# A change to a kernel

A Trainium2 kernel in raw Bass. Each change is traced through the code before it is run; then its result is given, and at the end why.

## The inputs

From the reference program:

~~~python
D_MODEL = 1024
BATCH = 1
SEQ = 512
DEPTH = 2
N_MIXERS = 2
N_META = 16
EXPAND = 2
E_POOL = EXPAND * D_MODEL
POOL_WINDOWS = (2, 4, 8, 16)
N_POOL_GROUPS = len(POOL_WINDOWS)
POOL_GROUP_DIM = E_POOL // N_POOL_GROUPS
E_HGRN = EXPAND * D_MODEL
HGRN_HEAD_DIM = 128
N_HGRN_HEADS = E_HGRN // HGRN_HEAD_DIM
CHUNK = 64
PAD_FRONT = (-N_META) % CHUNK
N_POOL_LAYERS = (DEPTH + 1) // 2
N_HGRN_LAYERS = DEPTH // 2
EPS = 1e-6
N_Q_HEADS = 8
N_KV_HEADS = 2
HEAD_DIM = 64
ATTN_WIDTH = N_Q_HEADS * HEAD_DIM
KV_WIDTH = N_KV_HEADS * HEAD_DIM
WINDOW = 128
ATTN_BLOCK = 128
GMLP_GROUPS = 4
GMLP_GROUP_DIM = 128
GMLP_WIDTH = GMLP_GROUPS * GMLP_GROUP_DIM
CHUNK_2 = 128
SPLITS = (ATTN_WIDTH, KV_WIDTH, KV_WIDTH, ATTN_WIDTH,
          GMLP_WIDTH, GMLP_WIDTH, GMLP_WIDTH, D_MODEL, D_MODEL)
IN_WIDTH = sum(SPLITS)
ALPHA = (2 * DEPTH) ** 0.25
BETA = (8 * DEPTH) ** -0.25
LN_EPS = 1e-5
_drawn_inputs = setup_inputs
def setup_inputs(seed=0):
    out = dict(first_inputs(seed))
    for name, value in second_inputs(seed + 1).items():
        if name != "x":
            out[name + "_2"] = value
    return out
def setup_inputs(seed=0):
    import zlib
    import numpy as np
    out = dict(_drawn_inputs(seed))
    spreads = {}
    factors = {'b_in_2': 8.0,
     'attn_sinks_2': 200.0,
     'gmlp_ln_g_2': 53.878,
     'gmlp_ln_b_2': 50.789,
     'w_spatial_2': 3.029,
     'b_spatial_2': 53.983,
     'b_out_2': 2.807,
     'w_branch_attn_2': 4.01}
    for name, (base, spread) in spreads.items():
        noise = np.random.default_rng([zlib.crc32(name.encode()), seed]).standard_normal(out[name].shape)
        drawn = base * np.exp(spread * noise) if base else spread * noise
        out[name] = __import__('jax').numpy.asarray(drawn.astype(out[name].dtype))
    for name, factor in factors.items():
        out[name] = (out[name] * factor).astype(out[name].dtype)
    return out
~~~

## The kernel

This version passes the check below. Parts that the changes do not touch are left out, as marked.

~~~python
from contextlib import ExitStack
import concourse.bass as bass
from concourse import mybir
F32 = mybir.dt.float32
F32R = mybir.dt.float32r
I32 = mybir.dt.int32
ALU = mybir.AluOpType
ACT = mybir.ActivationFunctionType
AX_X = mybir.AxisListType.X
P = 128
D = 1024
KT = D // P
META = 16
SEQ = 512
T = META + SEQ
TH = T // 2
NG = 4
GT = 4
E = 2048
NH = E // P
CH = SEQ // P
LEVELS = 7
MASKED = 5
EPS = 1e-6
LN_EPS = 1e-5
DEPTH = 2
IN2 = 4864
HD = 64
ATT_SCALE = HD ** -0.5
SLOPES = [2.0 ** -(n + 1) for n in range(8)]
ALPHA = (2 * DEPTH) ** 0.25
RAW = 2
PIECES = 4
AHEAD = 3
CREDIT = 2
# ... lines 36 to 39 left out
def plan_a():
    units = []
    for gg in range(2):
        m = 14 * gg
        units += [(gg, "v", n, "k8", m + n, 0) for n in range(4)]
        units += [(gg, "gate", n, "k8", m + 4 + n, 0) for n in range(4)]
        units += [(gg, "grp", n, "k4", m + 8 + n // 2, n % 2) for n in range(4)]
        units += [(gg, "out", n, "k4", m + 10 + n // 2, n % 2) for n in range(8)]
    return units
def plan_c():
    units, m, u = [], 0, 0
    def add(stage, first, count, kind):
        nonlocal m, u
        for n in range(count):
            half = n % 2 if kind == "k4" else 0
            units.append((stage, first + n, kind, m, half, u))
            m += {"k8": 1, "k4": n % 2, "vg": 4}[kind]
            u += 2 if kind == "vg" else 1
# ... lines 58 to 67 left out
A_PLAN = plan_a()
C_PLAN, WO_PIECE, WO_UNIT = plan_c()
WO_PIECES = 8
C_PIECES, C_UNITS = WO_PIECE + WO_PIECES, WO_UNIT + 2
A_ITERS, A_PIECES, A_UNITS = 2, 28, len(A_PLAN)
PAIR_UNITS = [("f", 0), ("f", 1), ("q", 0), ("q", 1), ("i", 0), ("i", 1), ("g", 0), ("g", 1)]
OUT_UNITS = 8
WO_LIN = WO_UNIT + 2
C_STEPS = WO_LIN + WO_PIECES
PA, UA = 0, KT
PB, UB = PA + A_ITERS * A_PIECES, UA + A_ITERS * A_UNITS
B_PIECES, B_STEPS = 20, 24
PC, UC = PB + NG * B_PIECES, UB + NG * B_STEPS
U7, P7 = UB + 8 + 24 * (NG - 2) + 16, PB + 8 + 20 * (NG - 2) + 16
PO2, PO3 = P7 + 8, P7 + 12
LC = U7 + 8 + 8
AC = (U7 + 8) // 2 + 1
def program(nc, a, out):
    with ExitStack() as ctx:
        def sb(name, shape, dt=F32, where=ctx):
            return where.enter_context(nc.sbuf_tensor(name, shape, dt))
        def sem(name):
            return ctx.enter_context(nc.semaphore(name))
        acc = [ctx.enter_context(nc.psum_tensor(f"acc{s}", [P, 2, 512], F32)) for s in range(2)]
        aux = ctx.enter_context(nc.psum_tensor("aux", [P, 2, 512], F32))
        aux2 = ctx.enter_context(nc.psum_tensor("aux2", [P, 2, 512], F32))
# ... lines 94 to 135 left out
        with ExitStack() as in_b:
            fb, kb, qb, ib, gb = [], [], [], [], []
            for p in range(2):
                for bufs, name, w in ((fb, "fb", T), (kb, "kb", T), (qb, "qb", SEQ), (ib, "ib", T),
                                      (gb, "gb", SEQ)):
                    bufs.append([sb(f"{name}{p}{x}", [P, w], where=in_b) for x in range(2)])
# ... lines 142 to 159 left out
            om = sb("om", [P, 32], where=in_b)
            masks = sb("masks", [P, P + 64 * MASKED], I32, where=in_b)
        in_c = ExitStack()
        xr = sb("xr", [P, CH, D], where=in_c)
# ... lines 164 to 204 left out
        def tokens_only(x):
            return x[:, :, :].rearrange("p k t -> p (k t)")[:, 0:KT * SEQ].rearrange("p (k t) -> p k t", k=KT)
# ... lines 207 to 255 left out
        def wait_apart(eng, name, *waits):
            for s, v in waits:
                eng.wait_ge(s, v)
            eng.sem_inc(passed[name], 1)
        def raw_view(kind, m):
            slot, q = raw[(m // 2) % RAW], m % 2
            if kind == "vg":
                return slot[:, 1024 * q:1024 * (q + 1)].rearrange("p (k n) -> p k n", k=2)
            w = 128 if kind == "k8" else 256
            return slot[:, :].rearrange("p (k n) -> p k n", n=2 * w)[:, :, q * w:(q + 1) * w]
        def piece(bufs, kind, m):
            return bufs[m % PIECES][:, :].rearrange("p (k n) -> p k n", k={"k8": 8, "k4": 4, "vg": 2}[kind])
        def split_hi(act, kind, m, landed, freed):
            act.wait_ge(raw_landed[(m // 2) % RAW], landed)
            if freed is not None:
                act.wait_ge(lin_done, freed)
            act.activation(piece(whi, kind, m), raw_view(kind, m), ACT.Copy).then_inc(hi_ready, 1)
        def split_lo(dve, kind, m, before):
            dve.wait_ge(hi_ready, before + m + 1)
            dve.tensor_tensor(piece(wlo, kind, m), raw_view(kind, m), piece(whi, kind, m),
                              ALU.subtract).then_inc(lo_ready, 1)
        def products(pe, dst, stat, mov, first, last):
            pe.matmul(dst, stat[0], mov[0], start=first, stop=False)
            pe.matmul(dst, stat[0], mov[1], start=False, stop=False)
            return pe.matmul(dst, stat[1], mov[0], start=False, stop=last)
        def unit(pe, slot, kind, m, half, K, rhs, tokens, k_wait=None, mid=None):
            hi, lo = piece(whi, kind, m), piece(wlo, kind, m)
            cols = slice(128 * half, 128 * half + 128)
            parts = [(0, 0 if rhs is of_xc else META, SEQ)] if tokens == SEQ else [(0, 0, TH), (1, TH, TH)]
            for n, (bank, t0, w) in enumerate(parts):
# ... lines 286 to 295 left out
        def of_x(k, t0, w):
            return xhi[:, k, t0:t0 + w], xlo[:, k, t0:t0 + w]
        def acc_all(slot):
            return acc[slot][:, :, 0:TH]
        def halves(ap):
            return ap.rearrange("p (b t) -> p b t", b=2)
        def weighted_hi(act, v, k, wcol):
            act.activation(xhi[:, k, :], h[:, k, :], ACT.Copy, scale=vec1[:, wcol + k:wcol + k + 1])\
               .then_inc(xhi_ready, 1)
        def weighted_lo(dve, v, k, wcol):
            dve.wait_ge(xhi_ready, 8 * v + k + 1)
            dve.scalar_tensor_tensor(out=xlo[:, k, :], in0=h[:, k, :], scalar=vec1[:, wcol + k:wcol + k + 1],
                                     in1=xhi[:, k, :], op0=ALU.mult, op1=ALU.subtract).then_inc(xlo_ready, 1)
        def square(act, v, k, t0):
            if k >= 2:
                act.wait_ge(sq_used, 8 * v + k - 1)
            act.activation(sq[k % 2][:, 0:T - t0], h[:, k, t0:T], ACT.Square).then_inc(sq_ready, 1)
        def root(act, v, tokens):
            act.wait_ge(ms_ready, 2 * v + 2)
            act.activation(rstd[:, 0:tokens], rstd[:, 0:tokens], ACT.Sqrt).then_inc(rstd_ready, 1)
        def weighted_inverse(dve, v):
            dve.wait_ge(sq_used, 8 * v + 8)
            inverse_vector(dve, v, aux[:, :, 0:TH], halves(rstd[:, :]), EPS, T)
        def norm_tensor(pe, v, tokens, tiles=range(KT)):
            parts = [(1, 0, SEQ)] if tokens == SEQ else [(0, 0, TH), (1, TH, TH)]
            for k in tiles:
                pe.wait_ge(sq_ready, 8 * v + k + 1)
                for bank, t0, w in parts:
                    mm = pe.matmul(aux[:, bank, 0:w], ones_d[:, :], sq[k % 2][:, t0:t0 + w],
                                   start=(k == 0), stop=(k == KT - 1))
                mm.then_inc(sq_used, 1)
        def inverse_vector(dve, v, src, dst, eps, tokens):
            dve.tensor_scalar(dst, src, eps, None, ALU.add).then_inc(ms_ready, 1)
            dve.wait_ge(ms_ready, 2 * v + 1)
            dve.reciprocal(rstd[:, 0:tokens], rstd[:, 0:tokens]).then_inc(ms_ready, 1)
            dve.wait_ge(rstd_ready, v + 1)
        def x_wait(pe, v):
            return lambda k: pe.wait_ge(xlo_ready, 8 * v + k + 1)
        def q_after(pair, level, x):
            return pair * 2 * (LEVELS + 1) + 2 * level + x + 1
        def k_after(pair, level, x, blocks=False):
            return pair * 4 * LEVELS + 4 * (level - 1) + 2 * x + (2 if blocks else 1)
        def at_level(x, par, m):
            whole = fb[par][x] if m == 1 else tb[x][m]
            n_meta = META // m if m <= META else 0
            n_all = n_meta + SEQ // m
            seq = whole[:, n_meta:n_all].rearrange("p (b two) -> p b two", two=2)
            both = whole[:, 0:n_all].rearrange("p (b two) -> p b two", two=2) if m < META else seq
            return both, seq
        def second_halves(ap, m):
            return ap.rearrange("p (b two m) -> p b two m", two=2, m=m)[:, :, 1, :]
        def first_halves(ap, m):
            return ap.rearrange("p (b two m) -> p b two m", two=2, m=m)[:, :, 0, :]
        def unmasked(level):
            return [(c, n) for c in range(CH) for n in range(64 >> (level - 1))] if level > MASKED else []
        def mask_of(level):
            if level == 0:
                return masks[:, None, 0:P].to_broadcast([P, CH, P])
            m = 2 ** (level - 1)
            cols = masks[:, P + 64 * (level - 1):P + 64 * level].rearrange("p (b m) -> p b m", m=m)
            return cols[:, None, :, :].to_broadcast([P, CH, 64 // m, m])
        STEPS = 6 + LEVELS
        STEP_AT = {s + (1 if s < LEVELS + 5 else 2): s for s in range(STEPS)}
        def b_tensor_step(pe, s, pair, par, z=None):
            for x in range(2):
                big, small = aux2[:, x, :], aux[:, x, :]
                if s == 0:
                    pe.wait_ge(on_ready, 1 + 2 * pair)
                    pe.wait_ge(zb_ready, 1 + 2 * pair)
                    for c in range(CH):
                        pe.transpose(big[:, P * c:P * c + P],
                                     ib[par][x][:, META + P * c:META + P * c + P], ident[:, :])
                    pe.transpose(small[0:META, 0:P], ib[par][x][:, 0:META], ident[:, :]).then_inc(vt_full, 1)
                elif s <= LEVELS + 1:
                    level = s - 1
                    if level == 0:
                        pe.wait_ge(k_ready, 1 + 2 * pair + x + 1)
                        pe.wait_ge(qg_ready, 2 + 4 * pair + x + 1)
                        pe.wait_ge(vt_ready, 4 * pair + 2 * x + 2)
                    else:
                        pe.wait_ge(q_step, q_after(pair, level - 1, x))
                        if level > 1:
                            pe.wait_ge(k_step, k_after(pair, level - 1, x))
                        pe.wait_ge(sc_done, 16 * pair + 2 * (level - 1) + x + 1)
                    m = 2 ** (level - 1) if level else None
                    for c, n in unmasked(level):
                        s0, t0 = P * c + 2 * m * n, P * c + 2 * m * n + m
                        mm = pe.matmul(small[2 * m * n:2 * m * n + m, m * c:m * c + m],
                                       kb[par][x][:, META + s0:META + s0 + m], qb[par][x][:, t0:t0 + m],
                                       start=True, stop=True)
                    for c in range(CH if level <= MASKED else 0):
                        keys = kb[par][x][:, META + P * c:META + P * c + P]
                        q = qb[par][x][:, P * c:P * c + P]
                        if level == 0:
                            dst = small[:, P * c:P * c + P]
                        else:
                            q = second_halves(q, m)
                            dst = small[:, 64 * c:64 * c + 64].rearrange("p (b m) -> p b m", m=m)
                        mm = pe.matmul(dst, keys, q, start=True, stop=True)
                    mm.then_inc(sc_full, 1)
                elif s == LEVELS + 2:
                    pe.wait_ge(k_step, k_after(pair, LEVELS, x))
                    pe.wait_ge(sc_done, 16 * pair + 14 + x + 1)
                    for c in range(CH - 1):
                        pe.transpose(big[:, P * c:P * c + P],
                                     kb[par][x][:, META + P * c:META + P * c + P], ident[:, :])
                    pe.transpose(big[0:META, 3 * P:4 * P], kb[par][x][:, 0:META], ident[:, :])\
                      .then_inc(kt_full, 1)
                elif s == LEVELS + 3:
                    pe.wait_ge(kt_ready, 4 * pair + 2 * x + 2)
                    pe.wait_ge(sc_done, 16 * pair + 14 + x + 1)
                    pe.matmul(small[:, 0:P], ktm[x][:, :], vtm[x][:, :], start=True, stop=True)
                    for c in range(CH - 1):
                        mm = pe.matmul(small[:, P * (c + 1):P * (c + 2)], kt[x][:, c, :], vt[x][:, c, :],
                                       start=True, stop=True)
                    mm.then_inc(kv_full, 1)
                elif s == LEVELS + 4:
                    pe.wait_ge(st_ready, 8 * pair + 4 * x + 4)
                    pe.wait_ge(q_step, q_after(pair, LEVELS, x))
                    for c in range(CH):
                        pe.matmul(big[:, P * c:P * c + P], ab[x][:, c, :], vt[x][:, c, :], start=True,
                                  stop=False)
                        mm = pe.matmul(big[:, P * c:P * c + P], qb[par][x][:, P * c:P * c + P],
                                       st[x][:, c, :], start=False, stop=True)
                    mm.then_inc(o_full, 1)
                else:
                    pe.wait_ge(on_ready, 1 + 2 * pair + x + 1)
                    for c in range(CH):
                        mm = pe.transpose(small[:, P * c:P * c + P], xn[x][:, P * c:P * c + P], ident[:, :])
                    mm.then_inc(ot_turned, 1)
        def b_vector_step(dve, s, pair, par, z=(zhib, zlob)):
            if 1 <= s <= LEVELS + 1:
                level = s - 1
                for x in range(2):
                    dve.wait_ge(sc_full, 16 * pair + 2 * level + x + 1)
                    q = qb[par][x][:, :]
                    if level == 0:
                        dve.tensor_tensor(q, q, fb[par][x][:, META:T], ALU.mult).then_inc(q_step, 1)
                        dve.copy_predicated(ab[x][:, :, :], mask_of(0),
                                            aux[:, x, :].rearrange("p (c t) -> p c t", c=CH))\
                           .then_inc(sc_done, 1)
                        continue
                    dve.wait_ge(sc_done, 16 * pair + 2 * (level - 1) + x + 1)
                    dve.wait_ge(q_step, q_after(pair, level - 1, x))
                    if level > 1:
                        dve.wait_ge(k_step, k_after(pair, level - 1, x, True))
                    m = 2 ** (level - 1)
                    nb = 64 // m
                    blocks = at_level(x, par, m)[1][:, :, 0]
                    dve.tensor_tensor(second_halves(q, m), second_halves(q, m),
                                      blocks.unsqueeze(2).to_broadcast([P, CH * nb, m]), ALU.mult)\
                       .then_inc(q_step, 1)
                    if level > MASKED:
                        for n in range(64 // m):
                            rows = slice(2 * m * n, 2 * m * n + m)
                            done = dve.tensor_copy(ab[x][rows, :, 2 * m * n + m:2 * m * (n + 1)],
                                                   aux[rows, x, 0:m * CH].rearrange("p (c t) -> p c t", c=CH))
                        done.then_inc(sc_done, 1)
                        continue
                    dst = ab[x][:, :, :].rearrange("p c (b two m) -> p c b two m", two=2, m=m)[:, :, :, 1, :]
                    dve.copy_predicated(dst, mask_of(level),
                                        aux[:, x, 0:256].rearrange("p (c b m) -> p c b m", c=CH, m=m))\
                       .then_inc(sc_done, 1)
            elif s == LEVELS + 3:
                for x in range(2):
                    if x == 0:
                        dve.wait_ge(k_step, k_after(pair, LEVELS, 1, True))
                    dve.wait_ge(kv_full, 2 * pair + x + 1)
                    dve.tensor_copy(st[x][:, 0, :], aux[:, x, 0:P]).then_inc(st_ready, 1)
                    for c in range(CH - 1):
                        dve.wait_ge(st_ready, 8 * pair + 4 * x + c + 1)
                        dve.scalar_tensor_tensor(out=st[x][:, c + 1, :], in0=st[x][:, c, :],
                                                 scalar=tb[x][128][:, c:c + 1],
                                                 in1=aux[:, x, P * (c + 1):P * (c + 2)],
                                                 op0=ALU.mult, op1=ALU.add).then_inc(st_ready, 1)
            elif s == LEVELS + 4:
# ... lines 472 to 476 left out
            elif s == LEVELS + 5:
                for x in range(2):
                    dve.wait_ge(ot_turned, 2 * pair + x + 1)
                    dve.wait_ge(qg_ready, 2 + 4 * pair + 2 + x + 1)
                    dve.scalar_tensor_tensor(out=og[x][:, :], in0=aux[:, x, :],
                                             scalar=vec1[:, bass.ds(ONW + 2 * pair + x, 1)],
                                             in1=gb[par][x][:, :], op0=ALU.mult, op1=ALU.mult)\
# ... lines 484 to 489 left out
        def b_scalar_step(act, s, pair, par, z=(zhib, zlob)):
            if s == 0:
                for x in range(2):
                    act.wait_ge(vt_full, 2 * pair + x + 1)
                    act.activation(vt[x][:, :, :], aux2[:, x, :].rearrange("p (c d) -> p c d", c=CH),
                                   ACT.Copy).then_inc(vt_ready, 1)
                    act.activation(vtm[x][:, :], aux[0:META, x, 0:P], ACT.Copy).then_inc(vt_ready, 1)
            elif s == LEVELS + 2:
                for x in range(2):
# ... lines 499 to 522 left out
        def pair_units(i, part):
            if part == "first":
                return 0, UB, PB
            if part == "last":
                return 2 * NG - 1, U7, P7
            k = 0 if part == "odd" else 1
            return 2 * i + 1 + k, UB + 8 + 8 * k + B_STEPS * i, PB + 8 + 8 * k + B_PIECES * i
        def pair_half(part, i):
            if part == "first":
                return UB // 2
            if part == "last":
                return U7 // 2
            return UB // 2 + (4 if part == "odd" else 8) + (B_STEPS // 2) * i
        def c_base(i):
            return LC + C_STEPS * i
        ATT = [(p, b) for p in range(4) for b in range(CH)]
        STEP_OF = {}
        FREED = {}
# ... lines 541 to 554 left out
        C_KIND = {m: "vg" for m in range(WO_PIECE, C_PIECES)}
# ... lines 556 to 558 left out
        def c_done(i, u):
            return AC + (C_UNITS // 2) * i + u // 2 + 1
# ... lines 561 to 580 left out
        C_ORDER = c_slots()
        def freed_c(M):
            i, m = divmod(M - PIECES, C_PIECES)
            return c_base(i) + FREED[m] if M >= PIECES else c_base(0) - PIECES + M + 1
        def of_xc(k, t0, w):
            return xch[:, k, t0:t0 + w], xcl[:, k, t0:t0 + w]
        GA_PIECES = next(e[3] for e in C_PLAN if e[0] == "ga") + AHEAD - 1
        block = ctx.enter_context(nc.Block())
        def load_chunk(sp, n, slot, src, kind, value):
            wait_apart(sp, "sp", (lo_ready, value))
            w = 256 if kind == "k8" else 512
            sp.dma_start(raw[slot][:, :].rearrange("p (k n) -> p k n", n=w), src)\
              .then_inc(raw_landed[slot], 16)
# ... lines 594 to 603 left out
        def _(sp):
            def const(dst, src):
                sp.dma_start(dst, src).then_inc(const_landed, 16)
# ... lines 607 to 625 left out
            def load_pair(i, part):
                pair, _, before = pair_units(i, part)
                for n, col in enumerate((E, 0, 2 * E, 3 * E)):
                    load_chunk(sp, n, n % 2, w_in_b[:, :, bass.ds(col + 256 * pair, 256)], "k8",
                               before + 2 * n - 2 + CREDIT)
            def load_out_b(g, before):
                for n in range(2):
                    load_chunk(sp, n, n % 2, w_out_b[:, bass.ds(GT * g, GT), 512 * n:512 * n + 512], "k4",
                               before + 2 * n - 2 + CREDIT)
# ... lines 635 to 651 left out
            for i in range(DEPTH):
# ... lines 653 to 669 left out
                for n, (kind, src) in enumerate(chunks):
                    N = C_PIECES // 2 * i + n
# ... lines 672 to 682 left out
        def _(pool):
# ... lines 684 to 689 left out
            with pool.Fori(0, NG) as i:
                for par in range(2):
                    pair = 2 * i + par
                    for level in range(1, LEVELS + 1):
                        for x in range(2):
# ... lines 695 to 699 left out
                            n = both.shape[1]
                            k = kb[par][x][:, 0 if m < META else META:T]
                            pool.tensor_tensor(first_halves(k, m), first_halves(k, m),
                                               both[:, :, 1].unsqueeze(2).to_broadcast([P, n, m]), ALU.mult)\
# ... lines 704 to 725 left out
        def _(pe):
# ... lines 727 to 741 left out
            with pe.Fori(0, A_ITERS) as i:
                for u, (gg, stage, n, kind, m, half) in enumerate(A_PLAN):
                    G = 2 * i + gg
# ... lines 745 to 755 left out
            def b_pair(i, part, process):
                pair, u0, p0 = pair_units(i, part)
                slot = 0
                def side():
                    nonlocal slot
                    if process is not None and slot in STEP_AT:
                        b_tensor_step(pe, STEP_AT[slot], *process)
                    slot += 1
                for j, (what, x) in enumerate(PAIR_UNITS):
                    pe.wait_ge(acc_done[x], pair_half(part, i) + j // 2)
                    pe.wait_ge(lo_ready, p0 + j + 1 + CREDIT)
                    unit(pe, x, "k8", j, 0, KT, of_x, T if what in "fi" else SEQ,
                         x_wait(pe, 1) if part == "first" and j == 0 else None, side)
                    side()
                    if part == "first" and j == 0:
                        norm_tensor(pe, 1, T)
            def b_out(g, u0h, p0):
                z = lambda k, t0, w: (zhib[:, k, :], zlob[:, k, :])
                for n in range(OUT_UNITS):
                    pe.wait_ge(acc_done[n % 2], u0h + n // 2)
                    pe.wait_ge(lo_ready, p0 + n // 2 + 1 + CREDIT)
                    unit(pe, n % 2, "k4", n // 2, n % 2, GT, z, SEQ,
                         (lambda k: pe.wait_ge(zblo_ready, 4 * g + k + 1)) if n == 0 else None)
# ... lines 779 to 820 left out
            BEFORE = [(2, 0), (2, 1), (3, 0), (3, 1), (0, 0), (0, 1), (1, 0), (1, 1)]
# ... lines 822 to 828 left out
            def turn(b, c):
                pe.wait_ge(x_ready, 4 * b + c + 1)
                pe.wait_ge(xtlo_ready, 4 * b + c)
                dst = aux2 if b else aux
                for k in range(KT):
                    mm = pe.transpose(dst[:, k // 4, P * (k % 4):P * (k % 4) + P],
                                      xr[:, c, P * k:P * k + P], ident[:, :])
                mm.then_inc(xt_full, 1)
# ... lines 837 to 848 left out
            def att_tensor(i, s):
                base = 16 * i
                if s < len(ATT):
# ... lines 852 to 857 left out
                    lo = 0 if b else P
                    pe.matmul(aux[:, 0, :].rearrange("p (x k) -> p x k", x=2)[:, :, lo:],
                              qc[:, p, P * b:P * b + P], kc[p // 2][:, :, P * (b - 1) + lo:P * (b + 1)],
                              start=True, stop=True).then_inc(asc_full, 1)
# ... lines 862 to 883 left out
            def side_tensor(i, what, n):
# ... lines 885 to 898 left out
                else:
                    pe.wait_ge(vn_step, 8 * i + 8)
                    pe.wait_ge(yg_step, 1 + 12 * i + max(3 * n - 2, 0))
                    for c in range(CH):
                        mm = pe.matmul(aux[:, 1, P * c:P * c + P], vn[:, c, P * n:P * n + P], wst[:, n, :],
                                       start=True, stop=True)
                    mm.then_inc(mix_full, 1)
            def q_part(i, u, half):
                M = C_PIECES * i + u
# ... lines 908 to 919 left out
            def wo_first(i):
                for s in range(2):
                    pe.wait_ge(acc_done[s], c_done(i, WO_UNIT + s) - 1)
                for q in range(4):
                    M = C_PIECES * i + WO_PIECE + q
# ... lines 925 to 937 left out
            def wo_second(i, c):
                if c >= 2:
                    pe.wait_ge(y1_ready, 4 * i + c - 1)
                for k in range(KT):
                    M = C_PIECES * i + WO_PIECE + 4 + k // 2
                    hi, lo = piece(whi, "vg", M), piece(wlo, "vg", M)
                    if c == 0 and k % 2 == 0:
                        pe.wait_ge(lo_ready, PC + M + 1 + CREDIT)
                    mm = products(pe, aux[:, c % 2, :],
                                  (mhi[:, k, P * c:P * c + P], mlo[:, k, P * c:P * c + P]),
                                  (hi[:, k % 2, :], lo[:, k % 2, :]), k == 0, k == KT - 1)
# ... lines 949 to 954 left out
            for i in range(DEPTH):
# ... lines 956 to 960 left out
                for (stage, index, kind, m, half, u), q, side in C_ORDER:
                    if stage == "q":
                        continue
                    M = C_PIECES * i + m
# ... lines 965 to 993 left out
        def _(act):
# ... lines 995 to 1008 left out
            def a_split(i, m):
                m += AHEAD
                kinds = (["k8"] * 8 + ["k4"] * 6) * 2 + ["k8"] * AHEAD
                freed = [max(n + 1 for n, e in enumerate(A_PLAN) if e[4] == f) for f in range(A_PIECES)]
                at = freed[m - PIECES] if m >= PIECES else m - PIECES + 1
                split_hi(act, kinds[m], m, 4 * PA + 4 * A_PIECES * i + 16 * (m // 4 + 1),
                         UA + A_UNITS * i + at)
            def u_hi(G, n):
                act.wait_ge(win_step, 1 + 24 * G + 6 * n + 6)
                act.activation(uhi[:, n, :], pu[n % 2][:, :], ACT.Copy).then_inc(uhi_ready, 1)
# ... lines 1019 to 1041 left out
            def b_split(p0, m, kind, freed):
                split_hi(act, kind, m % 4, 4 * p0 + 16 * (m // 4 + 1), freed)
            def b_pair(i, part, process, after):
                pair, u0, p0 = pair_units(i, part)
                par = int(part in ("odd", "last"))
                slot = 0
                def side():
                    nonlocal slot
                    if process is not None and slot in STEP_AT:
                        b_scalar_step(act, STEP_AT[slot], *process)
                    slot += 1
                for j, (what, x) in enumerate(PAIR_UNITS):
                    side()
                    side()
                    if what != "i":
                        act.wait_ge(acc_done[x], pair_half(part, i) + j // 2 + 1)
                    if what == "f":
                        act.wait_ge(qg_ready, 4 * pair + x + 1)
                        act.wait_ge(k_ready, 1 + 2 * pair)
                        act.activation(sgb[x][:, :], snb[x][:, :], ACT.Sigmoid).then_inc(sgb_ready, 1)
                        act.activation(snb[x][:, :], snb[x][:, :], ACT.Sigmoid, scale=-1.0)\
                           .then_inc(snb_ready, 1)
                    elif what == "q":
                        act.wait_ge(f_ready, 2 * pair + x + 1)
                        act.activation(sgb[x][:, 0:SEQ], qb[par][x][:, :], ACT.Sigmoid).then_inc(sgb_ready, 1)
                    elif what == "g":
                        act.wait_ge(qg_ready, 2 + 4 * pair + x + 1)
                        act.activation(sgb[x][:, 0:SEQ], gb[par][x][:, :], ACT.Sigmoid).then_inc(sgb_ready, 1)
                    m = j + AHEAD
                    b_split(p0, m, "k8" if m < 8 else after, u0 + m - 3)
            def b_out_splits(u0, p0, ahead):
                for n in range(1, OUT_UNITS, 2):
                    m = n // 2 + AHEAD
                    if m < 4 or ahead:
                        act.wait_ge(lin_done, u0 + n + 1)
                        freed = u0 if m == 3 else u0 + 2 * (m - 3)
                        b_split(p0, m, "k4" if m < 4 else "k8", freed)
# ... lines 1079 to 1098 left out
            def c_split_hi(m):
                split_hi(act, C_KIND[m % C_PIECES], m, 4 * PC + 16 * (m // 4 + 1), freed_c(m))
            def turned_hi(b, c):
                act.wait_ge(xt_full, 4 * b + c + 1)
                src = aux2 if b else aux
                act.activation(xch[:, :, P * c:P * c + P],
                               src[:, :, :].rearrange("p j (k t) -> p (j k) t", t=P), ACT.Copy)\
                   .then_inc(xthi_ready, 1)
            def deviation(b, c):
                act.wait_ge(ln_ready, 8 * b + 2 * c + 2)
                act.activation(lnst[:, c, 15:16], lnst[:, c, 15:16], ACT.Sqrt).then_inc(std_ready, 1)
            def squares(c):
                if c < 2:
                    act.wait_ge(bo_full, c + 1)
                    src, dst = acc[c][:, :, :], junk.rearrange("p (j n) -> p j n", j=2)
                else:
                    act.wait_ge(hrow_ready, c - 1)
                    src, dst = xr[:, c, :], junk
                act.activation(dst, src, ACT.Square, accum_out=lnst[:, c, 12:13]).then_inc(ss_ready, 1)
# ... lines 1118 to 1132 left out
            def att_scalar(i, s):
                base = 16 * i
                if s < len(ATT):
                    p, b = ATT[s]
                    lo, z = (0 if b else P), s % 2
                    act.wait_ge(arow, 4 * (base + s) + 4)
                    for x in range(2):
                        act.activation(pr[z][:, x, lo:], sc[z][:, x, lo:], ACT.Exp,
                                       bias=sm[z][:, 2, x:x + 1], accum_out=sm[z][:, 4, x:x + 1])\
                           .then_inc(aexp, 1)
                    act.activation(sm[z][:, 5, :], sm[z][:, 3, :], ACT.Exp).then_inc(aexp, 1)
            def att_scalar_turned(i, s):
                if 1 <= s <= len(ATT):
                    b = ATT[s - 1][1]
                    act.wait_ge(apt_full, 16 * i + s)
                    z, first = (s - 1) % 2, (0 if b else 1)
                    act.activation(pt[z][:, :, :].rearrange("p (x k) q -> p x k q", x=2)[:, :, first:, :],
                                   aux2[:, 0, :].rearrange("p (x k q) -> p x k q", x=2, k=2)[:, :, first:, :],
                                   ACT.Copy).then_inc(apt_ready, 1)
                if s >= 2 and ATT[s - 2][1] == CH - 1:
                    p = ATT[s - 2][0]
                    act.wait_ge(ya_ready, 1 + 4 * i + p + 1)
                    act.activation(yah[:, p, :], sq[p % 2][:, 0:SEQ], ACT.Copy).then_inc(yahi_ready, 1)
            for i in range(DEPTH):
                def bias(col):
                    return vec2[:, NIN2 * i + col:NIN2 * i + col + 1]
                act.wait_ge(lin_done, c_base(i))
                act.dma_start(brow, a["b_out_2"][i:i + 1, :].to_broadcast([P, D])).then_inc(brow_landed, 16)
                def rows(dst, src):
                    act.dma_start(dst, src).then_inc(lc_landed, 16)
                def row(name, w):
                    return a[name][i:i + 1, :].to_broadcast([P, w])
                rows(ws, a["w_spatial_2"].rearrange("l g t s -> t (l g) s")[:, 4 * i:4 * i + 4, :])
                rows(bvg[:, :], a["b_in_2"][i:i + 1, P * COL2["vg"]:P * COL2["vg"] + 512]
                     .to_broadcast([P, 512]))
                rows(gvg[:, :], row("gmlp_ln_g_2", 512))
                rows(bevg[:, :], row("gmlp_ln_b_2", 512))
                rows(bsp[:, :, :].rearrange("p g t -> p (g t)"),
                     a["b_spatial_2"].rearrange("l g t -> l (g t)")[i:i + 1, :].to_broadcast([P, 512]))
                rows(sinks[:, :], row("attn_sinks_2", 8))
                for (stage, index, kind, m, half, u), q, side in C_ORDER:
                    slot, n = u % 2, index % 4
# ... lines 1175 to 1226 left out
                    M = m + q + AHEAD
# ... lines 1228 to 1233 left out
                if i < DEPTH - 1:
                    M = C_PIECES * (i + 1)
# ... lines 1236 to 1251 left out
        def _(dve):
# ... lines 1253 to 1292 left out
            def u_lo(G, n):
                dve.wait_ge(uhi_ready, 4 * G + n + 1)
                dve.tensor_tensor(ulo[:, n, :], pu[n % 2][:, :], uhi[:, n, :], ALU.subtract)\
                   .then_inc(ulo_ready, 1)
            def silu_a(G, n):
                dve.wait_ge(siga_ready, 4 * G + n + 1)
                dve.tensor_tensor(ga[:, n, :], ga[:, n, :], sga[n % 2][:, :], ALU.mult).then_inc(ga_ready, 1)
            A_KINDS = (["k8"] * 8 + ["k4"] * 6) * 2 + ["k8"] * AHEAD
# ... lines 1301 to 1308 left out
                        if n == 0:
                            dve.wait_ge(pads_ready, 4)
                        dve.wait_ge(win_step, 1 + w0 - 6 * min(n, 1))
                        dve.tensor_tensor(halves(v[:, META:META + T]), acc_all(slot), halves(rstd[:, :]),
                                          ALU.mult).then_inc(acc_done[slot], 1)
                        dve.wait_ge(acc_done[slot], done)
                        def coef(j):
                            return pool_c[:, bass.ds(G, 1), j:j + 1].rearrange("p g c -> p (g c)")
                        def shifted(buf, by):
                            return buf[:, META - by:META - by + T]
                        if n:
                            dve.wait_ge(win_step, 1 + w0)
                        dve.tensor_tensor(shifted(spad[0], 0), shifted(v, 1), shifted(v, 0), ALU.add)\
                           .then_inc(win_step, 1)
                        for j, by in enumerate((2, 4, 8)):
                            dve.wait_ge(win_step, 1 + w0 + j + 1)
                            src, dst = spad[j % 2], spad[1 - j % 2]
                            dve.scalar_tensor_tensor(out=shifted(dst, 0), in0=shifted(src, by), scalar=coef(j),
                                                     in1=shifted(src, 0), op0=ALU.mult, op1=ALU.add)\
                               .then_inc(win_step, 1)
                        dve.wait_ge(win_step, 1 + w0 + 4)
                        dve.tensor_tensor(spad[1][:, META:2 * META], spad[1][:, META:2 * META],
                                          pool_c[:, bass.ds(G, 1), 4:20].rearrange("p g c -> p (g c)"),
                                          ALU.mult).then_inc(win_step, 1)
                        dve.wait_ge(win_step, 1 + w0 + 5)
                        if n >= 2:
                            dve.wait_ge(ulo_ready, 4 * G + n - 1)
                        dve.scalar_tensor_tensor(out=pu[slot][:, :], in0=shifted(spad[1], 0), scalar=coef(3),
                                                 in1=shifted(v, 0), op0=ALU.mult, op1=ALU.subtract)\
                           .then_inc(win_step, 1)
                    elif stage == "gate":
                        dve.tensor_tensor(halves(ga[:, n, :]), acc_all(slot), halves(rstd[:, :]),
                                          ALU.mult).then_inc(acc_done[slot], 1)
                        if n:
                            silu_a(G, n - 1)
                    elif stage == "grp":
                        if n == 0:
                            silu_a(G, GT - 1)
                        dve.wait_ge(ga_ready, 4 * G + n + 1)
                        if n >= 2:
                            dve.wait_ge(zalo_ready, 4 * G + n - 1)
                        dve.scalar_tensor_tensor(out=halves(pz[slot][:, :]), in0=acc_all(slot),
                                                 scalar=vec1[:, bass.ds(PSC + GT * G + n, 1)],
                                                 in1=halves(ga[:, n, :]), op0=ALU.mult, op1=ALU.mult)\
                           .then_inc(acc_done[slot], 1)
                    else:
                        dve.wait_ge(lin_done, UA + A_UNITS * i + u + 1)
                        dve.tensor_tensor(halves(h[:, n, :]), acc_all(slot), halves(h[:, n, :]), ALU.add)\
                           .then_inc(acc_done[slot], 1)
                    if stage == "v" and n or stage == "gate" and n == 0:
                        u_lo(G, (n - 1) % 4)
                    if stage == "grp":
                        dve.wait_ge(zahi_ready, 4 * G + n + 1)
                        dve.tensor_tensor(zloa[:, n, :], pz[slot][:, :], zhia[:, n, :], ALU.subtract)\
                           .then_inc(zalo_ready, 1)
                    if kind == "k8" or half == 1:
                        split_lo(dve, A_KINDS[m + AHEAD], m + AHEAD, PA + A_PIECES * i)
            for k in range(KT):
                weighted_lo(dve, 1, k, NW1)
            weighted_inverse(dve, 1)
            def b_pair(i, part, process, after):
                pair, u0, p0 = pair_units(i, part)
                par = int(part in ("odd", "last"))
                slot = 0
                def side():
                    nonlocal slot
                    if process is not None and slot in STEP_AT:
                        b_vector_step(dve, STEP_AT[slot], *process)
                    slot += 1
                def finish(j):
                    what, x = PAIR_UNITS[j]
                    col = bass.ds(2 * pair + x, 1)
                    if what == "f":
                        dve.wait_ge(sgb_ready, 6 * pair + x + 1)
                        dve.tensor_scalar(fb[par][x][:, :], sgb[x][:, :], oml[:, col], lb[:, col],
                                          ALU.mult, ALU.add).then_inc(f_ready, 1)
                        dve.wait_ge(snb_ready, 2 * pair + x + 1)
                        dve.tensor_scalar(kb[par][x][:, :], snb[x][:, :], oml[:, col], None, ALU.mult)\
                           .then_inc(k_ready, 1)
                    elif what in "qg":
                        dve.wait_ge(sgb_ready, 6 * pair + (3 if what == "q" else 5) + x)
                        dst = (qb if what == "q" else gb)[par][x]
                        dve.tensor_tensor(dst[:, :], dst[:, :], sgb[x][:, 0:SEQ], ALU.mult)\
                           .then_inc(qg_ready, 1)
                for j, (what, x) in enumerate(PAIR_UNITS):
                    side()
                    dve.wait_ge(lin_done, u0 + j + 1)
                    if what in "fi":
                        dst = (snb if what == "f" else ib[par])[x]
                        if what == "f":
                            dve.wait_ge(k_ready, 1 + 2 * pair)
                        dve.tensor_tensor(halves(dst[:, :]), acc_all(x), halves(rstd[:, :]), ALU.mult)\
                           .then_inc(acc_done[x], 1)
                    else:
                        dst = (qb if what == "q" else gb)[par][x]
                        dve.tensor_tensor(dst[:, :], acc[x][:, 0, :], rstd[:, META:T], ALU.mult)\
                           .then_inc(acc_done[x], 1)
                    if j:
                        finish(j - 1)
                    side()
                    m = j + AHEAD
                    split_lo_at(p0, m, "k8" if m < 8 else after)
                finish(7)
            def split_lo_at(p0, m, kind):
                dve.wait_ge(hi_ready, p0 + m + 1)
                dve.tensor_tensor(piece(wlo, kind, m), raw_view(kind, m), piece(whi, kind, m),
                                  ALU.subtract).then_inc(lo_ready, 1)
            def b_out(u0, p0, ahead):
                for n in range(OUT_UNITS):
                    dve.wait_ge(lin_done, u0 + n + 1)
                    dve.tensor_tensor(h[:, n, META:T], acc[n % 2][:, 0, :], h[:, n, META:T], ALU.add)\
                       .then_inc(acc_done[n % 2], 1)
                    m = n // 2 + AHEAD
                    if n % 2 and (m < 4 or ahead):
                        split_lo_at(p0, m, "k4" if m < 4 else "k8")
            b_pair(None, "first", None, "k8")
            dve.wait_ge(mask_landed, 16)
            dve.wait_ge(a_zero, 2)
            with dve.Fori(0, NG - 2) as i:
                b_pair(i, "odd", (2 * i, 0), "k8")
                b_pair(i, "even", (2 * i + 1, 1), "k4")
# ... lines 1430 to 1439 left out
            def c_split_lo(M):
                split_lo(dve, C_KIND[M % C_PIECES], M, PC)
            def turned_lo(b, c):
                dve.wait_ge(xthi_ready, 4 * b + c + 1)
                src = aux2 if b else aux
                dve.tensor_tensor(xcl[:, :, P * c:P * c + P],
                                  src[:, :, :].rearrange("p j (k t) -> p (j k) t", t=P),
                                  xch[:, :, P * c:P * c + P], ALU.subtract).then_inc(xtlo_ready, 1)
            def h_row(c):
                src = aux2
                if c == 2:
                    dve.wait_ge(bo_full, 3)
                else:
                    dve.wait_ge(lin_done, LC)
                dve.wait_ge(acc_done[c % 2], (U7 + 8) // 2 + 1)
                row = xr[:, c, :].rearrange("p (j n) -> p j n", j=2)
                dve.tensor_tensor(row, src[:, :, :], row, ALU.add).then_inc(hrow_ready, 1)
            def root_of(b, c, src, *scale):
                dve.tensor_scalar(lnst[:, c, 14:15], src, *scale).then_inc(ln_ready, 1)
                dve.wait_ge(ln_ready, 8 * b + 2 * c + 1)
                dve.reciprocal(lnst[:, c, 15:16], lnst[:, c, 14:15]).then_inc(ln_ready, 1)
            def rms_row(c):
                dve.wait_ge(ss_ready, c + 1)
                root_of(0, c, lnst[:, c, 12:13], 1.0 / D, EPS, ALU.mult, ALU.add)
                dve.wait_ge(std_ready, c + 1)
                if c == 0:
                    dve.wait_ge(fnw_landed, 16)
                row = xr[:, c, :].rearrange("p (j n) -> p j n", j=2)
                dve.scalar_tensor_tensor(out=row, in0=acc[c][:, :, :] if c < 2 else row,
                                         scalar=lnst[:, c, 15:16],
                                         in1=fnw[:, :].rearrange("p (j n) -> p j n", j=2),
                                         op0=ALU.mult, op1=ALU.mult).then_inc(x_ready, 1)
# ... lines 1472 to 1485 left out
            def y_first(i, c):
                if c < CH - 1:
                    dve.wait_ge(y0_full, 3 * i + c + 1)
                else:
                    dve.wait_ge(lin_done, c_base(i) + WO_LIN + 4)
                dve.wait_ge(res_ready, 4 * i + c + 1)
                row = xr[:, c, 0:512]
                dve.tensor_tensor(row, acc[c // 2][:, c % 2, :], row, ALU.add)\
                   .then_inc(acc_done[c // 2] if c % 2 else y0_even, 1)
                dve.wait_ge(acc_done[c // 2] if c % 2 else y0_even,
                            c_done(i, WO_UNIT + c // 2) if c % 2 else 2 * i + c // 2 + 1)
                dve.bn_stats(lnst[:, c, 0:6], row).then_inc(bn_ready, 1)
            def y_second(i, c):
# ... lines 1499 to 1502 left out
                row = xr[:, c, 512:1024]
                dve.tensor_tensor(row, aux[:, c % 2, :], row, ALU.add).then_inc(y1_ready, 1)
                dve.wait_ge(y1_ready, 4 * i + c + 1)
                dve.bn_stats(lnst[:, c, 6:12], row).then_inc(bn_ready, 1)
# ... lines 1507 to 1518 left out
            def residual(i, c):
                if c == 0:
                    dve.wait_ge(brow_landed, 16 * i + 16)
                dve.scalar_tensor_tensor(out=xr[:, c, :], in0=xr[:, c, :], scalar=ALPHA, in1=brow,
                                         op0=ALU.mult, op1=ALU.add).then_inc(res_ready, 1)
            def att_vector(i, s):
                base = 16 * i
                if s < len(ATT):
# ... lines 1527 to 1529 left out
                    for x in range(2):
                        dve.scalar_tensor_tensor(out=sc[z][:, x, lo:], in0=nd[:, lo:], scalar=SLOPES[2 * p + x],
                                                 in1=aux[:, 0, 2 * P * x + lo:2 * P * (x + 1)],
                                                 op0=ALU.mult, op1=ALU.add).then_inc(asc_ready, 1)
                    dve.wait_ge(asc_ready, 1 + 2 * (base + s) + 2)
# ... lines 1535 to 1562 left out
            def mix_vector(i, g):
                y, w0 = xn[g % 2][:, 0:SEQ], 12 * i + 3 * g
                dve.wait_ge(mix_full, 4 * i + g + 1)
                dve.tensor_tensor(y.rearrange("p (c t) -> p c t", c=CH),
                                  aux[:, 1, :].rearrange("p (c t) -> p c t", c=CH),
                                  bsp[:, g:g + 1, :].to_broadcast([P, CH, P]), ALU.add).then_inc(yg_step, 1)
                dve.wait_ge(yg_step, 1 + w0 + 1)
                dve.tensor_tensor(y, y, ug[:, g, :], ALU.mult).then_inc(yg_step, 1)
                dve.wait_ge(yg_step, 1 + w0 + 2)
                dve.tensor_tensor(y, y, zg[:, g, :], ALU.mult).then_inc(yg_step, 1)
                dve.wait_ge(yghi_ready, 4 * i + g + 1)
                dve.tensor_tensor(ygl[:, g, :], y, ygh[:, g, :], ALU.subtract).then_inc(yglo_ready, 1)
            def vg_norm(i):
                w0 = 14 * i
                for c in range(CH):
                    dve.wait_ge(vgg_ready, 4 * i + c + 1)
                    dve.bn_stats(vgst[:, c, 0:6], vn[:, c, :]).then_inc(vgn, 1)
                for c in range(CH):
                    wait_apart(dve, "dve", (vgn, w0 + 4 + c))
                    dve.bn_aggr(vgst[:, c, 6:8], vgst[:, c, 0:6]).then_inc(vgn, 1)
                dve.wait_ge(vgn, w0 + 8)
                dve.tensor_scalar(vgr[:, :], vgst[:, :, 7], LN_EPS, None, ALU.add).then_inc(vgn, 1)
                dve.wait_ge(vgn, w0 + 9)
                dve.reciprocal(vgr[:, :], vgr[:, :]).then_inc(vgn, 1)
            def vg_scale(i):
                dve.wait_ge(vgr_ready, i + 1)
                for c in range(CH):
                    v = vn[:, c, :]
                    dve.tensor_scalar(v, v, vgst[:, c, 6:7], vgr[:, c:c + 1], ALU.subtract, ALU.mult)\
                       .then_inc(vgn, 1)
            def c_split(M):
                kind = C_KIND[M % C_PIECES]
                dve.wait_ge(raw_landed[(M // 2) % RAW], 4 * PC + 16 * (M // 4 + 1))
                dve.wait_ge(lin_done, freed_c(M))
                dve.tensor_copy(piece(whi, kind, M), raw_view(kind, M)).then_inc(hi_ready, 1)
            for i in range(DEPTH):
                for (stage, index, kind, m, half, u), q, side in C_ORDER:
# ... lines 1600 to 1629 left out
                    M = m + q + AHEAD
# ... lines 1631 to 1655 left out
                M = C_PIECES * i
# ... lines 1657 to 1679 left out
_INS = ["x", "meta_tokens", "norm_w", "pool_w_in", "pool_w_grp", "pool_scale", "pool_w_out", "hgrn_w_in",
# ... lines 1681 to 1683 left out
def shape_constants(np):
# ... lines 1685 to 1690 left out
    masks = [s == np.arange(P)[None, :]]
    for level in range(MASKED):
        m = 2 ** level
        t = np.array([t for t in range(P) if t & m])[None, :]
# ... lines 1695 to 1700 left out
def kernel(**inputs):
# ... lines 1702 to 1707 left out
    for name, value in [(n, inputs[n]) for n in _INS] + list(shape_constants(np).items()):
        x = np.ascontiguousarray(value)
        arrays[f"in_{name}"] = x
        args[name] = nc.dram_tensor(f"in_{name}", x.shape, _mybir.dt.from_np(x.dtype), kind="ExternalInput").ap()
    out = nc.dram_tensor("out_0", (1, SEQ, D), F32, kind="ExternalOutput").ap()
# ... lines 1713 to 1716 left out
~~~

## The check

Each version is built for the chip and then run in the instruction-level simulator with its race detector on. The run must end, and the outputs must be finite and agree with the reference within bounds. A version can fail by a data race, a semaphore race, a deadlock, NaN or inf, wrong values, a read of memory that it has not written, or a refusal by the build. The simulator fills memory that was never written with NaN and refuses most reads of bytes that still belong to an earlier tile.

## Change 1, to the kernel above

~~~diff
--- before.py
+++ after.py
@@ -383,14 +383,16 @@
                         mm = pe.matmul(small[2 * m * n:2 * m * n + m, m * c:m * c + m],
                                        kb[par][x][:, META + s0:META + s0 + m], qb[par][x][:, t0:t0 + m],
                                        start=True, stop=True)
-                    for c in range(CH if level <= MASKED else 0):
-                        keys = kb[par][x][:, META + P * c:META + P * c + P]
-                        q = qb[par][x][:, P * c:P * c + P]
+                    for c, n in [(c, n) for c in range(CH) for n in range(4)] if level <= MASKED else []:
+                        rows = slice(32 * n, 32 * n + 32)
+                        keys = kb[par][x][:, META + P * c + 32 * n:META + P * c + 32 * n + 32]
+                        q = qb[par][x][:, P * c + 32 * n:P * c + 32 * n + 32]
                         if level == 0:
-                            dst = small[:, P * c:P * c + P]
+                            dst = small[rows, P * c + 32 * n:P * c + 32 * n + 32]
                         else:
                             q = second_halves(q, m)
-                            dst = small[:, 64 * c:64 * c + 64].rearrange("p (b m) -> p b m", m=m)
+                            dst = small[rows, 64 * c + 16 * n:64 * c + 16 * n + 16]
+                            dst = dst.rearrange("p (b m) -> p b m", m=m)
                         mm = pe.matmul(dst, keys, q, start=True, stop=True)
                     mm.then_inc(sc_full, 1)
                 elif s == LEVELS + 2:
~~~

### Trace

1. The diff has one hunk, in `b_tensor_step`, branch `1 <= s <= LEVELS + 1`.
   - The loop over `c` becomes a loop over 16 pairs `(c, n)` when `level <= MASKED`.
   - `keys` shrinks from 128 columns of `kb` to 32, and `q` from 128 columns of `qb` to 32.
   - `dst` at level 0 becomes `small[rows, P*c+32n : +32]`; at levels 1 to 5 it becomes `small[rows, 64c+16n : +16]`.
   - `small` is `aux[:, x, :]`, one bank. No semaphore line is edited.

2. Addresses at level 0. First trip c=0, n=0: keys at 16:48 of `kb`, q at 0:32, dst rows 0:32, columns 0:32. Middle trip c=1, n=2: keys at 16+128+64=208:240, q at 192:224, dst rows 64:96, columns 192:224. Last trip c=3, n=3: keys at 496:528, where T=528; q at 480:512; dst rows 96:128, columns 480:512. Every access stays inside its tensor, and key s lands on row s of its chunk as before.

3. Addresses at levels 1 to 5. At level 1, m=1: `second_halves` of 32 columns has shape [128,16,1], and dst is 16 columns split as (16,1). At level 3, m=4: [128,4,4] against (4,4). At level 5, m=16: [128,1,16] against (1,16). The full form packed 64 second-half columns per chunk; block n supplies columns 16n to 16n+15 of them. The last trip ends at 192+48+16=256, the end of the `aux[:, x, 0:256]` read. The packing is unchanged.

4. Are the omitted products needed? Row block n now holds only columns of block n. Level 0 uses the mask `s == np.arange(P)[None, :]`, which selects only the diagonal. A level with stride m pairs a first half with a second half inside a 2m block; m=16 gives 2m=32, aligned to the new blocks. The printed unmasked branch shows that pairing: rows 2mn to 2mn+m, columns 2mn+m onward. The mask expression for levels 1 to 5 is partly left out, but the packed layout and that pairing agree with blocks of at most 32. All selected pairs are therefore computed.

5. What does the vector read see outside the diagonal blocks? `dve.copy_predicated(ab[x][:, :, :], mask_of(0), aux[:, x, :]...)` still covers all 128 rows and 512 columns. Before pair 0, `norm_tensor` writes `aux[:, bank, 0:w]` with w=TH=264, and step 0 writes `small[0:META, 0:P]`. The printed lines show no writer for off-diagonal elements in columns 264:512. Lines that could write them at kernel start are left out. Should they hold NaN, the mask is zero there, so `copy_predicated` leaves `ab` as it stood; a_zero is awaited before the loop. No arithmetic multiplies the unselected value. The remaining question is whether the simulator objects to such a masked source at all; this is an exposure, not a shown failure.

6. Levels 1 to 5 read columns 0:256. Those were fully covered by the norm's 264 columns and partly overwritten later, so unselected elements are old finite values.

7. Is the shape legal? Stationary is [128,32], moving [128,32] or 16 columns, output 32 partitions at 0, 32, 64 or 96. The Trainium skill's TensorE page allows column tiles starting at 0/32/64/96, provided the output's start partition matches. Start 96 is not seen in the unmasked branch, which uses 0 and 64. The page permits it; the builder's own check is not shown.

8. Do the `start=True` products disturb each other? The PSUM page says a first matmul clears written bits, not data, over its bank and quadrant. Each product is complete alone with `stop=True`, so the four chunks in one quadrant keep their data. Different column tiles may use one bank on disjoint partitions, and all contract over 128 rows, so no different row tiles meet.

9. Counts and order: `mm.then_inc(sc_full, 1)` follows the last of 16 products, still one increment per x and level. The TensorE page says matmuls complete in program order, so this covers the earlier 15. For levels 6 and 7 the new list is empty and `mm` comes from the unmasked loop. The `sc_done` and `q_step` waits before the products remain, closing the bank hazard with the previous read.

10. Forecast: the values and order hold. The riskiest access is the level 0 read of off-diagonal `aux` elements on pair 0, closed by the zero mask in `copy_predicated`; the start at partition 96 is second, closed by the column tile rule. Passing is favoured, with moderate doubt from these two.

Verdict before the run: it passes the check (chance of passing: 57 in 100).

### Result

The version read memory that it had not written, or went out of bounds.

~~~text
RuntimeError: Attempt to read data for psum tensor aux (id: 3) accessed memory that's partially uninitialized
~~~

## Trying a fix

Step 5 already found this exposure: on pair 0, level 0, `copy_predicated` reads all of `aux[:, x, :]`, while off-diagonal elements in columns 264:512 have no printed writer. The message's partially uninitialized read of psum tensor `aux` fits; a zero mask does not excuse it. The read must shrink to the four diagonal blocks.

~~~diff
--- before.py
+++ after.py
@@ -434,7 +434,10 @@
                     if level == 0:
                         dve.tensor_tensor(q, q, fb[par][x][:, META:T], ALU.mult).then_inc(q_step, 1)
-                        dve.copy_predicated(ab[x][:, :, :], mask_of(0),
-                                            aux[:, x, :].rearrange("p (c t) -> p c t", c=CH))\
-                           .then_inc(sc_done, 1)
+                        for n in range(4):
+                            rows, cols = slice(32 * n, 32 * n + 32), slice(32 * n, 32 * n + 32)
+                            done = dve.copy_predicated(
+                                ab[x][rows, :, cols], masks[rows, None, cols].to_broadcast([32, CH, 32]),
+                                aux[rows, x, :].rearrange("p (c t) -> p c t", c=CH)[:, :, cols])
+                        done.then_inc(sc_done, 1)
                         continue
                     dve.wait_ge(sc_done, 16 * pair + 2 * (level - 1) + x + 1)
~~~

Each copy now reads only rows and columns that the level 0 products wrote, and the diagonal mask selects nothing elsewhere. `sc_done` still rises once per x, on the last of four disjoint copies, as in the unmasked branch. Levels 1 to 5 read only columns 0:256, which the norm's 264 columns filled. The remaining risks are the sliced mask's form and a later fault hidden by this one; both look small. Chance of passing: 86 in 100.

The patched version passed the check.

The pass bears out that the level 0 read of `aux` was the fault and that `masks[rows, None, cols]` is accepted as a mask; the patched version was not run on a chip. The patch cures it by reading just the written blocks. It issues four copies per `x` in place of one, and keeps every narrowed product. Lines that could write `aux` at kernel start are left out; that some element of the old level 0 read had no writer rests on the message and on this pass. Levels 1 to 5 still read unselected elements in columns 0:256, which stay defined only through earlier writes such as the norm's.

## Why change 1 failed

The rule comes from the message and the check: every element of a predicated copy's source must have been written, and a zero mask does not exempt one. Before the change, four products with `dst = small[:, P * c:P * c + P]` wrote the whole bank just ahead of the read, so it did not depend on older contents.

A chip makes no such check, and the values should be right there even without the patch: `mask_of(0)` selects the diagonal, inside the written blocks. The Trainium skill's PSUM page states that data in PSUM persist within a process until they are overwritten, so old bytes would be read and discarded. This is inferred, not run.

The trace in hindsight. Step 5 found the place and left open whether the simulator objects to a masked source; its line "No arithmetic multiplies the unselected value." is true but does not answer that. Per row, the level 0 products write 4 × 32 = 128 of the 512 columns read, and `norm_tensor` stops at TH = 264, which confirms the gap that step 5 had named. The false step is step 10, which closed the open question without evidence, with "closed by the zero mask in `copy_predicated`", naming the fault as the riskiest access while forecasting a pass.

Step 6 holds on the printed lines: 256 columns lie under the 264, and the patched version passes with those reads unchanged. Step 7's doubt about start partition 96 is not borne out: the patched version keeps those products.

To carry over. When a change narrows what is written, compare the full operand of each later read, a predicated copy's source included, with everything written to those bytes before it. In this checker the mask did not excuse unwritten elements.
